# A change to a kernel

A Trainium2 kernel in Tile. Each change is traced through the code before it is run; then its result is given, and at the end why.

## The inputs

From the reference program:

~~~python
D_MODEL = 1024
BATCH = 1
SEQ = 256
DEPTH = 1
N_HEADS_ATT = 8
HEAD_DIM_ATT = 64
ATT_WIDTH = N_HEADS_ATT * HEAD_DIM_ATT
MOBA_BLOCK = 256
MOBA_TOPK = 3
MOBA_QCHUNK = 16
N_HEADS_RW = 8
HEAD_DIM_RW = 64
RW_WIDTH = N_HEADS_RW * HEAD_DIM_RW
DECAY_LORA = 64
ICLR_LORA = 64
VMIX_LORA = 32
RW_SHIFT_WIDTH = 3 * RW_WIDTH + DECAY_LORA + ICLR_LORA
IN_WIDTHS = (ATT_WIDTH, ATT_WIDTH, ATT_WIDTH, ATT_WIDTH, RW_SHIFT_WIDTH, RW_WIDTH, D_MODEL, D_MODEL)
D_IN = 4 * ATT_WIDTH + RW_SHIFT_WIDTH + RW_WIDTH + 2 * D_MODEL
RMS_EPS = 1e-6
GN_EPS = 64e-5
L2_EPS = 1e-12
NEG_INF = -1e30
kernel_name = "hybrid_moba_rwkv7_gated_block"
_drawn_inputs = setup_inputs
def setup_inputs(seed: int = 0) -> dict:
    key = jax.random.key(seed)
    ks = jax.random.split(key, 24)
    f32 = jnp.float32
    L, D, Lv = DEPTH, D_MODEL, DEPTH - 1
    def nrm(k, shape, scale):
        return jax.random.normal(k, shape, f32) * scale
    return {
        "x": nrm(ks[0], (BATCH, SEQ, D), 1.0),
        "norm_pre": 1.0 + nrm(ks[1], (L, D), 0.05),
        "norm_post": 1.0 + nrm(ks[2], (L, D), 0.05),
        "w_in": nrm(ks[3], (L, D, D_IN), D ** -0.5),
        "rw_mu": jax.random.uniform(ks[4], (L, RW_SHIFT_WIDTH), f32, 0.0, 1.0),
        "rw_w0": jax.random.uniform(ks[5], (L, RW_WIDTH), f32, -6.0, 0.5),
        "rw_w_up": nrm(ks[6], (L, DECAY_LORA, RW_WIDTH), 0.1 * DECAY_LORA ** -0.5),
        "rw_a0": nrm(ks[7], (L, RW_WIDTH), 0.5),
        "rw_a_up": nrm(ks[8], (L, ICLR_LORA, RW_WIDTH), 0.5 * ICLR_LORA ** -0.5),
        "rw_k_k": 0.85 + nrm(ks[9], (L, RW_WIDTH), 0.05),
        "rw_k_a": 1.0 + nrm(ks[10], (L, RW_WIDTH), 0.05),
        "rw_r_k": nrm(ks[11], (L, RW_WIDTH), 0.1),
        "rw_ln_g": 1.0 + nrm(ks[12], (L, RW_WIDTH), 0.05),
        "rw_ln_b": nrm(ks[13], (L, RW_WIDTH), 0.02),
        "rw_vmix_down": nrm(ks[14], (Lv, D, VMIX_LORA), D ** -0.5),
        "rw_vmix_mu": jax.random.uniform(ks[15], (Lv, VMIX_LORA), f32, 0.0, 1.0),
        "rw_vmix_up": nrm(ks[16], (Lv, VMIX_LORA, RW_WIDTH), 0.5 * VMIX_LORA ** -0.5),
        "rw_vmix0": nrm(ks[17], (Lv, RW_WIDTH), 0.5),
        "w_up_att": nrm(ks[18], (L, ATT_WIDTH, D), ATT_WIDTH ** -0.5),
        "w_up_rw": nrm(ks[19], (L, RW_WIDTH, D), RW_WIDTH ** -0.5),
        "w_out": nrm(ks[20], (L, D, D), D ** -0.5),
    }
def setup_inputs(seed=0):
    import zlib
    import numpy as np
    out = dict(_drawn_inputs(seed))
    spreads = {}
    factors = {'rw_w_up': 8.0, 'rw_ln_b': 4.428}
    for name, (base, spread) in spreads.items():
        noise = np.random.default_rng([zlib.crc32(name.encode()), seed]).standard_normal(out[name].shape)
        drawn = base * np.exp(spread * noise) if base else spread * noise
        out[name] = __import__('jax').numpy.asarray(drawn.astype(out[name].dtype))
    for name, factor in factors.items():
        out[name] = (out[name] * factor).astype(out[name].dtype)
    return out
~~~

## The kernel

This version passes the check below. Parts that the changes do not touch are left out, as marked.

~~~python
from contextlib import ExitStack
import concourse.bass as bass
import concourse.tile as tile
from concourse import mybir
from concourse.masks import make_identity
from concourse._compat import with_exitstack
F32 = mybir.dt.float32
F32R = mybir.dt.float32r
BF16 = mybir.dt.bfloat16
AF = mybir.ActivationFunctionType
ALU = mybir.AluOpType
PSUM = bass.MemoryType.PSUM
DRAM = bass.MemoryType.DRAM
P = 128
T = 256
D = 1024
KD = D // P
NP = 4
C = 64
NCH = T // C
DECAY_SCALE = 0.6065306597126334
RMS_EPS = 1e-6
GN_EPS = 64e-5
BIG = 1e33
DMA_SLOTS, DMA_SLOTS2 = 10, 16
WBUFS = 4
WARM = 26
HP = 100000
HP_FROM = 5
R_ATT, R_SUB, R_CH = 0.32, 0.75, 0.8
NORM_SLOTS = 4
LORA_SLOTS = 4
LOOKAHEAD = 4
PV_NPRE, PV_MU, PV_W0, PV_A0, PV_KK, PV_KA, PV_RK, PV_LNG, PV_LNB = 0, 8, 21, 25, 29, 33, 37, 41, 45
PV_N = 49
@with_exitstack
def block_kernel(ctx: ExitStack, tc: tile.TileContext, x, wp, pv, lora, npost, out):
    nc = tc.nc
    const = ctx.enter_context(tc.tile_pool(name="const", bufs=1))
    wraw_p = ctx.enter_context(tc.tile_pool(name="wraw", bufs=4))
    whi_p = ctx.enter_context(tc.tile_pool(name="whi", bufs=WBUFS))
    wlo_p = ctx.enter_context(tc.tile_pool(name="wlo", bufs=WBUFS))
    tmp = ctx.enter_context(tc.tile_pool(name="tmp", bufs=2))
    ps_mm = ctx.enter_context(tc.tile_pool(name="ps_mm", bufs=3, space=PSUM))
    ps_sm = ctx.enter_context(tc.tile_pool(name="ps_sm", bufs=3, space=PSUM))
    ps_two = ctx.enter_context(tc.tile_pool(name="ps_two", bufs=1, space=PSUM))
    dram = ctx.enter_context(tc.tile_pool(name="dscratch", bufs=1, space=DRAM))
    def mmps():
        return ps_mm.tile([P, 512], F32, name="mmps")
    def smps():
        return ps_sm.tile([P, 512], F32, name="smps")
    def twops():
        return ps_two.tile([P, 2, 512], F32, name="twops")
    def ct(shape, name, dt=F32):
        return const.tile(shape, dt, name=name)
    def tt(shape, name, dt=F32, bufs=None):
        return tmp.tile(shape, dt, name=name, **({} if bufs is None else {"bufs": bufs}))
    def hp(on=True):
        return tc.high_priority(HP if on else 0)
    def tg():
        return tmp.tile([P, T], F32, name="gen", bufs=10)
    def p4(ps):
        return ps[:, 0:NP * C].rearrange("p (q n) -> p q n", q=NP)
    pvt = ct([P, PV_N], "pvt")
    nc.scalar.dma_start(out=pvt, in_=pv)
    nc.scalar.preload_act_table_set("sigmoid_and_others")
    xt = [tt([P, D], "slot") for _ in range(2)]
    for i in range(2):
        nc.sync.dma_start(out=xt[i], in_=x[i * P:(i + 1) * P, :])
    lor = ct([P, 2, 512], "gz")
    def pvc(off, j):
        return pvt[:, off + j:off + j + 1]
    ident = ct([P, P], "ident")
    make_identity(nc, ident)
    mhalf = ct([P, NP], "mhalf")
    nc.gpsimd.memset(mhalf, -0.5)
    wz = tt([P, P], "rk", bufs=1).bitcast(BF16)
    nc.vector.memset(wz, 0.0)
    wps = smps()
    for _ in range(WARM):
        nc.tensor.matmul(out=wps[:, 0:256], lhsT=wz[:, 0:P], rhs=wz, start=True, stop=True)
    ready = []
    issued = [0]
    last_split = []
    def split_tiles(b):
        if b >= wp.shape[0] - 4:
            return last_split.pop(0)
        return whi_p.tile([P, 1024], F32R, name="whi"), wlo_p.tile([P, 1024], F32R, name="wlo")
    def wfetch(halves=False):
        raw = wraw_p.tile([P, 1024], F32, name="wraw")
        for sl in (slice(0, 512), slice(512, 1024)) if halves else (slice(0, 1024),):
            nc.sync.dma_start(out=raw[:, sl], in_=wp[issued[0]][:, sl])
        issued[0] += 1
        return raw, *split_tiles(issued[0] - 1)
    def wsplit(w, a, b):
        raw, hi, lo = w
        cast = nc.scalar.copy(out=hi[:, a:b], in_=raw[:, a:b])
        nc.vector.tensor_tensor(out=lo[:, a:b], in0=raw[:, a:b], in1=hi[:, a:b], op=ALU.subtract)
        return cast
    def wblock():
        while len(ready) < LOOKAHEAD and issued[0] < wp.shape[0]:
            w = wfetch()
            with hp(issued[0] > HP_FROM):
                wsplit(w, 0, 1024)
            ready.append(w[1:])
        return ready.pop(0)
    def mm3(o, lh, ll, rh, rl, first, last):
        nc.tensor.matmul(out=o, lhsT=lh, rhs=rh, start=first, stop=False)
        nc.tensor.matmul(out=o, lhsT=lh, rhs=rl, start=False, stop=False)
        nc.tensor.matmul(out=o, lhsT=ll, rhs=rh, start=False, stop=last)
    hh = ct([P, KD, T], "hh", F32R)
    hl = ct([P, KD, T], "hl", F32R)
    ss = ct([P, 4], "ss")
    rs = ct([P, 2], "rs")
    sq = [tt([P, NCH, P], "ar").rearrange("p a b -> p (a b)") for _ in range(2)]
    first = [wfetch(halves=n == 0) for n in range(4)]
    started = [mmps() for _ in range(3)]
    ET = mybir.EngineType
    with tc.manual_schedule(engines={ET.Activation, ET.DVE, ET.PE, ET.Pool}):
        for i in range(2):
            nc.scalar.activation(out=sq[0], in_=xt[i][:, 0:512], func=AF.Square, scale=1.0 / 32, accum_out=ss[:, 2 * i:2 * i + 1])
            nc.vector.scalar_tensor_tensor(out=sq[1], in0=xt[i][:, 512:D], scalar=1.0 / D, in1=xt[i][:, 512:D], op0=ALU.mult, op1=ALU.mult,
                                           accum_out=ss[:, 2 * i + 1:2 * i + 2])
            r = rs[:, i:i + 1]
            nc.vector.tensor_scalar(out=r, in0=ss[:, 2 * i:2 * i + 1], scalar1=ss[:, 2 * i + 1:2 * i + 2], scalar2=RMS_EPS, op0=ALU.add, op1=ALU.add)
            normed = nc.gpsimd.tensor_tensor(out=r, in0=r, in1=mhalf[:, 0:1], op=ALU.pow)
        def x_scale(i, a, b, eng):
            if eng is nc.scalar:
                nc.scalar.activation(out=xt[i][:, a:b], in_=xt[i][:, a:b], func=AF.Identity, scale=rs[:, i:i + 1])
            else:
                eng.tensor_scalar(out=xt[i][:, a:b], in0=xt[i][:, a:b], scalar1=rs[:, i:i + 1], scalar2=None, op0=ALU.mult)
        x_scale(0, 0, 512, nc.vector)
        x_scale(0, 512, D, nc.scalar)
        x_scale(1, 0, 384, nc.vector)
        x_scale(1, 384, 768, nc.scalar)
        x_scale(1, 768, D, nc.vector)
        omu = ct([P, 13], "omu")
        nc.vector.tensor_scalar(out=omu, in0=pvt[:, PV_MU:PV_MU + 13], scalar1=-1.0, scalar2=1.0, op0=ALU.mult, op1=ALU.add)
        oka = ct([P, 4], "oka")
        nc.vector.tensor_scalar(out=oka, in0=pvt[:, PV_KA:PV_KA + 4], scalar1=-1.0, scalar2=1.0, op0=ALU.mult, op1=ALU.add)
        two = twops()
        banks = [two[:, 0], two[:, 1]] + [smps() for _ in range(3)]
        place = [(0, 0), (1, 0), (2, 0), (2, 1), (3, 0), (3, 1), (4, 0), (4, 1)]
        xps = [banks[b][:, h * T:(h + 1) * T] for b, h in place]
        def x_tr(i, j):
            nc.tensor.transpose(out=xps[j][:, i * P:(i + 1) * P], in_=xt[i][:, j * P:(j + 1) * P], identity=ident)
        def x_evac(j):
            nc.scalar.activation(out=hh[:, j, :], in_=xps[j], func=AF.Identity, scale=pvc(PV_NPRE, j))
            nc.vector.scalar_tensor_tensor(out=hl[:, j, :], in0=xps[j], scalar=pvc(PV_NPRE, j), in1=hh[:, j, :],
                                           op0=ALU.mult, op1=ALU.subtract)
        def mm_hi(n, k):
            ws = first[n][1][:, k * P:(k + 1) * P]
            nc.tensor.matmul(out=started[n][:, 0:T], lhsT=ws, rhs=hh[:, k, :], start=(k == 0), stop=False)
            nc.tensor.matmul(out=started[n][:, 0:T], lhsT=ws, rhs=hl[:, k, :], start=False, stop=False)
        def mm_lo(n):
            nc.vector.tensor_tensor(out=first[n][2], in0=first[n][0], in1=first[n][1], op=ALU.subtract)
            for k in range(KD):
                nc.tensor.matmul(out=started[n][:, 0:T], lhsT=first[n][2][:, k * P:(k + 1) * P], rhs=hh[:, k, :], start=False, stop=(k == KD - 1))
        for i in range(2):
            for j in range(KD):
                x_tr(i, j)
        nc.vector.tensor_copy(out=first[0][1][:, 0:512], in_=first[0][0][:, 0:512])
        for j in range(5):
            x_evac(j)
            mm_hi(0, j)
            if j == 1:
                nc.vector.tensor_copy(out=first[0][1][:, 512:D], in_=first[0][0][:, 512:D])
        nc.scalar.copy(out=first[1][1], in_=first[1][0])
        for j in range(5):
            mm_hi(1, j)
        for j in range(5, KD):
            x_evac(j)
            mm_hi(0, j)
            mm_hi(1, j)
        nc.scalar.copy(out=first[2][1], in_=first[2][0])
        mm_lo(0)
        for k in range(KD):
# ... lines 178 to 180 left out
        split_3 = wsplit(first[3], 0, 1024)
    ready.append(first[3][1:])
    nc.sync.dma_start(out=lor, in_=lora.rearrange("r (n c) -> r n c", n=2))
    with tc.issue_after(normed.ins):
        onesb = ct([P, P], "onesb")
        nc.gpsimd.memset(onesb, 0.0)
        nc.gpsimd.memset(onesb[0:64, 0:64], 1.0)
        nc.gpsimd.memset(onesb[64:128, 64:128], 1.0)
        cent = ct([P, 64], "cent")
        for h in range(2):
            nc.gpsimd.tensor_scalar(out=cent[64 * h:64 * h + 64, :], in0=ident[64 * h:64 * h + 64, 64 * h:64 * h + 64],
                                    scalar1=1.0, scalar2=-1.0 / 64, op0=ALU.mult, op1=ALU.add)
        msk = ct([P, P], "msk")
        nc.gpsimd.memset(msk, 1.0)
# ... lines 195 to 202 left out
        dist = ct([P, T], "dist")
        nc.gpsimd.iota(dist, pattern=[[-1, T]], base=P, channel_multiplier=1, allow_small_or_imprecise_dtypes=True)
        nc.gpsimd.affine_select(out=dist, in_=dist, pattern=[[-1, T]], compare_op=ALU.is_ge, fill=BIG, base=P, channel_multiplier=1)
        qsc = ct([P, NP], "qsc")
# ... lines 207 to 209 left out
    def pump():
        for lane in lanes:
            lane.pump()
    def proj_tile():
        if started:
            return started.pop(0)[:, 0:T]
        hi, lo = wblock()
        ps = mmps()
        for k in range(KD):
            mm3(ps[:, 0:T], hi[:, k * P:(k + 1) * P], lo[:, k * P:(k + 1) * P], hh[:, k, :], hl[:, k, :], k == 0, k == KD - 1)
            if k in (2, 4, 7):
                pump()
        return ps[:, 0:T]
    def shift(ps, m, dst):
        with hp():
            nc.scalar.activation(out=dst, in_=ps, func=AF.Identity, scale=omu[:, m:m + 1])
            nc.vector.scalar_tensor_tensor(out=dst[:, 1:T], in0=ps[:, 0:T - 1], scalar=pvc(PV_MU, m), in1=dst[:, 1:T],
                                           op0=ALU.mult, op1=ALU.add)
    ARE = ct([P, NP, NCH, P], "ARE")
    ARO = ct([P, NP, NCH, P], "ARO")
    SCE = ct([P, NP, NCH, P], "SCE")
    SCO = ct([P, NP, NCH, P], "SCO")
    BK = ct([P, NP, NCH, 3 * C], "BK")
    BKt = ct([P, 3, 2, NP, C], "BKt")
    SVE = ct([P, NCH, NP, C], "SVE")
    SVO = ct([P, NCH, NP, C], "SVO")
    UVE = ct([P, NCH, NP, C], "UVE")
    UVO = ct([P, NCH, NP, C], "UVO")
    X64 = ct([P, NP, NCH, C], "X64")
    Gc = ct([P, NP, NCH, 1], "Gc")
    bonv = ct([P, NP, T], "bonv")
    nc.gpsimd.memset(SVE[0:64, 0], 0.0)
    nc.gpsimd.memset(SVO[64:128, 0], 0.0)
    nc.gpsimd.memset(X64[32:64, :, :, 0:32], 0.0)
    nc.gpsimd.memset(X64[96:128, :, :, 0:32], 0.0)
    rnt = ct([P, NP, NCH], "rnt")
    rn2 = ct([64, 2, NP, NCH], "rn2")
    rnf = ct([64, 32], "rnf")
    wda = ct([P, T], "wda")
    lrs = ct([P, 2, 512], "yah", F32R)
    wax = ct([P, 2, 2, T], "yal", F32R)
    LH = (slice(0, 64), slice(64, 128))
    with tc.issue_after(split_3.ins):
        nc.scalar.copy(out=lrs, in_=lor)
    for n in range(2):
        nc.gpsimd.tensor_tensor(out=lrs[LH[1 - n], n], in0=lor[LH[1 - n], n], in1=lrs[LH[1 - n], n], op=ALU.subtract)
    sgs, aas = [], []
    sga, aaa = ct([P, NP, T], "qT"), ct([P, NP, T], "kT")
    def c4(ap):
        return ap.rearrange("p (c t) -> p c t", c=NCH)
    def wda_phase():
        ps = proj_tile()
        shift(ps, 12, wda)
        both = tt([P, 512], "ysb", bufs=1).rearrange("p (n t) -> p n t", n=2)
        nc.scalar.activation(out=both[LH[0], 0], in_=wda[LH[0]], func=AF.Tanh)
        nc.gpsimd.tensor_copy(out=both[LH[1], 1], in_=wda[LH[1]])
        for n in range(2):
            nc.sync.dma_start(out=both[LH[1 - n], n], in_=both[LH[n], n])
        nc.scalar.copy(out=wax[:, 0], in_=both)
        nc.vector.tensor_tensor(out=wax[:, 1], in0=both, in1=wax[:, 0], op=ALU.subtract)
    last_sig, last_soft = [], []
    def after(e, last):
        tc.add_manual_dep(e.ins, last[-1].ins.name, mybir.DependencyInfo(mybir.DependencyClass.NoSync, mybir.DependencyReason.DATA),
                          reason="table order")
    def one_group(mms):
        for m in mms[1:]:
            after(m, mms[:1])
    def lora_phase():
        for _ in range(LORA_SLOTS):
            yield
        for p in range(NP):
            pl = smps().rearrange("p (n t) -> p n t", n=2)
            fs = slice(p * P, (p + 1) * P)
            for n, (dst, off, lst) in enumerate(((sga, PV_W0, sgs), (aaa, PV_A0, aas))):
                for i in range(2):
                    nc.tensor.matmul(out=pl[:, n], lhsT=lrs[:, n, fs], rhs=wax[:, i, n], start=(i == 0), stop=(i == 1))
                last_sig.append(nc.scalar.activation(out=dst[:, p, :], in_=pl[:, n], func=AF.Sigmoid, bias=pvc(off, p)))
                lst.append(dst[:, p, :])
            yield
    ks, rs_, vs = [None] * NP, [None] * NP, [None] * NP
    def k_phase(p):
        ps = proj_tile()
        k = tt([P, T], "k")
        shift(ps, 4 + p, k)
        ks[p] = k
    def r_phase(p):
        ps = proj_tile()
        r = tt([P, T], "r")
        shift(ps, p, r)
        rs_[p] = r
    def v_phase(p):
        ps = proj_tile()
        v = tt([P, T], "v")
        shift(ps, 8 + p, v)
        vs[p] = v
    def pair_phase(p):
        k2 = tg()
        nc.scalar.activation(out=k2, in_=ks[p], func=AF.Square, scale=pvc(PV_KK, p))
        cs = tg()
        nc.vector.tensor_tensor_scan(out=cs, data0=rst, data1=sgs[p], initial=0.0, op0=ALU.mult, op1=ALU.add)
        Gl = tt([P, NCH, C + 1], "Gl")
        nc.gpsimd.memset(Gl[:, :, 0:1], 1.0)
        after(nc.scalar.activation(out=Gl[:, :, 1:C + 1], in_=c4(cs), func=AF.Exp, scale=-DECAY_SCALE), last_sig)
        nc.gpsimd.tensor_copy(out=Gc[:, p], in_=Gl[:, :, C:C + 1])
        gi = tg()
        nc.scalar.activation(out=gi, in_=cs, func=AF.Exp, scale=DECAY_SCALE)
        yield
        kap = tg()
        nc.scalar.activation(out=kap, in_=ks[p], func=AF.Identity, scale=pvc(PV_KK, p))
        km = tg()
        nc.scalar.activation(out=km, in_=aas[p], func=AF.Identity, scale=pvc(PV_KA, p), bias=oka[:, p:p + 1])
        nc.vector.tensor_tensor(out=km, in0=km, in1=ks[p], op=ALU.mult)
        yield
        ar = tt([P, NCH, P], "ar")
        nc.vector.scalar_tensor_tensor(out=ar[:, :, 0:C], in0=c4(kap), scalar=-1.0, in1=Gl[:, :, 0:C], op0=ALU.mult, op1=ALU.mult)
        nc.vector.tensor_tensor(out=ar[:, :, C:2 * C], in0=c4(rs_[p]), in1=Gl[:, :, 1:C + 1], op=ALU.mult)
        nc.sync.dma_start(out=ARE[0:64, p], in_=ar[0:64])
        nc.sync.dma_start(out=ARO[64:128, p], in_=ar[64:128])
        yield
        nc.vector.tensor_tensor(out=BK[:, p, :, C:2 * C], in0=c4(km), in1=c4(gi), op=ALU.mult)
        nc.vector.tensor_tensor(out=kap, in0=kap, in1=aas[p], op=ALU.mult)
        nc.vector.tensor_tensor(out=BK[:, p, :, 0:C], in0=c4(kap), in1=c4(gi), op=ALU.mult)
        nc.sync.dma_start(out=BK[64:128, p, :, 2 * C:3 * C], in_=BK[64:128, p, :, 0:C])
        rk = tg()
        nc.vector.scalar_tensor_tensor(out=rk, in0=rs_[p], scalar=pvc(PV_RK, p), in1=km, op0=ALU.mult, op1=ALU.mult)
        yield
        mm = nc.tensor.matmul
        pb = smps()
        mm(out=pb[:, 0:T], lhsT=onesb, rhs=rk, start=True, stop=True)
        bv = tg()
        nc.vector.tensor_tensor(out=bv, in0=pb[:, 0:T], in1=vs[p], op=ALU.mult)
        for h in range(2):
            nc.sync.dma_start(out=bonv[LH[p % 2], p // 2 * 2 + h, :], in_=bv[LH[h]])
        yield
        scs = twops().rearrange("p h (c n) -> p h c n", c=NCH)
        pvv = smps().rearrange("p (c n) -> p c n", c=8)
        mms = []
        for c in range(NCH):
            for half in range(2):
                for h in (1, 0):
                    o = h ^ half
                    mms.append(mm(out=scs[LH[o], h, c, :], lhsT=BK[LH[h], p, c, C * (h + o):C * (h + o + 1)], rhs=ar[LH[h], c, :], start=True, stop=True))
        for c in range(NCH):
            mms.append(mm(out=pvv[64:128, c, :], lhsT=vs[p][0:64, c * C:(c + 1) * C], rhs=cent[0:64, :], start=True, stop=True))
            mms.append(mm(out=pvv[0:64, c, :], lhsT=vs[p][64:128, c * C:(c + 1) * C], rhs=cent[64:128, :], start=True, stop=True))
        for c in range(NCH):
            mms.append(mm(out=pvv[0:64, NCH, 2 * c:2 * c + 2], lhsT=k2[:, c * C:(c + 1) * C], rhs=onesb[:, 0:P:64], start=True, stop=True))
        one_group(mms)
        nc.vector.tensor_scalar(out=rn2[:, :, p, :], in0=pvv[0:64, NCH, 0:2 * NCH].rearrange("t (c h) -> t h c", h=2), scalar1=1e-24, scalar2=None, op0=ALU.max)
        for sl, a, b in ((slice(64, 128), SVE, UVE), (slice(0, 64), SVO, UVO)):
            nc.scalar.copy(out=a[sl, :, p, :], in_=pvv[sl, 0:NCH, :])
            nc.sync.dma_start(out=b[sl, :, p, :], in_=a[sl, :, p, :])
        for sc, kd, sct, kr in ((scs[:, 0], ARE, SCE, LH[1]), (scs[:, 1], ARO, SCO, LH[0])):
            nc.vector.tensor_tensor(out=sct[:, p], in0=sc, in1=msk.unsqueeze(1).broadcast_to([P, NCH, P]), op=ALU.mult)
            nc.sync.dma_start(out=kd[kr, p], in_=sct[kr, p])
            nc.gpsimd.memset(sct[kr, p], 0.0)
        yield
    def bkt_phase(c):
        for h in range(2):
            sl = slice(64 * h, 64 * h + 64)
            ps = p4(smps())
            for p in range(NP):
                nc.tensor.transpose(out=ps[:, p, :], in_=BK[sl, p, c, C * h:C * h + P], identity=ident[sl, sl])
            nc.scalar.copy(out=BKt[:, c, h], in_=ps)
    def inverse_phase():
        dn = dram.tile([64, 32, 32], F32, name="dn")
        dx, dt_ = (dram.tile([64, 32, 32], F32, name=n) for n in ("dx", "dt"))
        for q in range(4):
            o = 32 * (q % 2)
            nc.sync.dma_start(out=dn[16 * q:16 * q + 16].rearrange("b s t -> s b t"),
                              in_=[SCE, SCO][q // 2][32 * q:32 * q + 32, :, :, o:o + 32].rearrange("s p c t -> s (p c) t"))
        nc.vector.reciprocal(out=rn2, in_=rn2)
        nc.vector.tensor_copy(out=rnt[0:64], in_=rn2[:, 0])
        nc.sync.dma_start(out=rnt[64:128], in_=rn2[:, 1])
        rp = smps()
        nc.tensor.transpose(out=rp[0:32, 0:64], in_=rn2.rearrange("t h p c -> t (h p c)"), identity=ident[0:64, 0:64])
        rtt = tg()[0:32, 0:64]
        nc.scalar.copy(out=rtt, in_=rp[0:32, 0:64])
        for q in range(4):
            nc.gpsimd.dma_start(out=rnf[16 * q:16 * q + 16, :], in_=rtt[16 * (q // 2):16 * (q // 2) + 16, 32 * (q % 2):32 * (q % 2) + 32])
        fl = tt([P, 32, 32], "slot")[0:64]
        nc.gpsimd.dma_start(out=fl, in_=dn)
        tb = tt([P, 32, 32], "slot")[0:64]
        nc.gpsimd.memset(tb, 0.0)
        nc.gpsimd.memset(tb.rearrange("b s t -> b (s t)")[:, 0:1024:33], 1.0)
        for c in range(DMA_SLOTS):
            if c < NCH - 1:
                bkt_phase(c)
            yield
        yield R_SUB
        for s in range(31):
            n = 31 - s
            pr = tg()[0:64, 0:n * (s + 1)].rearrange("b (t j) -> b t j", j=s + 1)
            nc.vector.scalar_tensor_tensor(out=pr, in0=fl[:, s, s + 1:32].unsqueeze(2).broadcast_to([64, n, s + 1]), scalar=rnf[:, s:s + 1],
                                           in1=tb[:, s, 0:s + 1].unsqueeze(1).broadcast_to([64, n, s + 1]), op0=ALU.mult, op1=ALU.mult)
            nc.vector.tensor_tensor(out=tb[:, s + 1:32, 0:s + 1], in0=tb[:, s + 1:32, 0:s + 1], in1=pr, op=ALU.add)
            yield
        yield 1.0
        xb = tt([P, 32, 32], "slot")[0:64]
        nc.vector.tensor_copy(out=xb, in_=tb.rearrange("b t j -> b j t"))
        for dst, src in ((dx, xb), (dt_, tb)):
            nc.gpsimd.dma_start(out=dst, in_=src)
        for q in range(4):
            for src, o in ((dx, 0), (dt_, 32)) if q % 2 == 0 else ((dx, 32),):
                nc.gpsimd.dma_start(out=X64[32 * q:32 * q + 32, :, :, o:o + 32].rearrange("s p c t -> s (p c) t"),
                                    in_=src[16 * q:16 * q + 16].rearrange("b s t -> s b t"))
        for _ in range(DMA_SLOTS2):
            yield
        for r0 in (0, 64):
            t11 = X64[r0:r0 + 32, :, :, 32:64]
            nc.vector.tensor_tensor(out=t11, in0=t11, in1=rnt[r0:r0 + 32].unsqueeze(3).broadcast_to([32, NP, NCH, 32]), op=ALU.mult)
        yps = smps().rearrange("p (q c n) -> p q c n", q=NP, c=NCH)
        for p in range(NP):
            for c in range(NCH):
                for r0 in (0, 64):
                    nc.tensor.matmul(out=yps[r0 + 32:r0 + 64, p, c, :], lhsT=[SCE, SCO][r0 // 64][r0:r0 + 32, p, c, 32:64], rhs=X64[r0:r0 + 32, p, c, 32:64],
                                     start=True, stop=True)
        ysb = tt([P, 512], "ysb", bufs=1).rearrange("p (q c n) -> p q c n", q=NP, c=NCH)
        nc.scalar.copy(out=ysb[32:64], in_=yps[32:64])
        nc.vector.tensor_copy(out=ysb[96:128], in_=yps[96:128])
        yield
        xps = smps().rearrange("p (q c n) -> p q c n", q=NP, c=NCH)
        for p in range(NP):
            for c in range(NCH):
                for r0 in (0, 64):
                    nc.tensor.matmul(out=xps[r0:r0 + 32, p, c, :], lhsT=ysb[r0 + 32:r0 + 64, p, c, :],
                                     rhs=X64[r0 + 32:r0 + 64, p, c, 32:64], start=True, stop=True)
        nc.scalar.copy(out=X64[0:32, :, :, 32:64], in_=xps[0:32])
        nc.vector.tensor_copy(out=X64[64:96, :, :, 32:64], in_=xps[64:96])
        yield
    EV = (0, slice(0, 64), ARE, SVE, UVE, SCE)
    OD = (1, slice(64, 128), ARO, SVO, UVO, SCO)
    mm = nc.tensor.matmul
    def chunk_in(c):
        w = p4(smps())
        mms = [mm(out=w[fs, p, :], lhsT=AR[:, p, c, 0:C], rhs=SV[:, c, p, :], start=True, stop=True)
               for p in range(NP) for h, fs, AR, SV, UV, SC in (OD, EV)]
        wsb = p4(tg())
        nc.scalar.copy(out=wsb, in_=w)
        return wsb, mms
    def chunk_out(c):
        o = p4(smps())
        mms = []
        for p in range(NP):
            for h, fs, AR, SV, UV, SC in (EV, OD):
                mms.append(mm(out=o[fs, p, :], lhsT=AR[:, p, c, C:2 * C], rhs=SV[:, c, p, :], start=True, stop=False))
            for h, fs, AR, SV, UV, SC in (EV, OD):
                mms.append(mm(out=o[fs, p, :], lhsT=SC[:, p, c, C:2 * C], rhs=UV[:, c, p, :], start=False, stop=True))
        o2, osb = p4(tg()), p4(tg())
        nc.scalar.activation(out=o2, in_=o, func=AF.Square)
        nc.scalar.copy(out=osb, in_=o)
        nm.gens.append(norm_chunk(c, osb, o2))
        return mms
    def chunks_phase():
        wsb, mms = chunk_in(0)
        one_group(mms)
        yield R_CH
        for c in range(NCH):
            u = p4(smps())
            one_group([mm(out=u[fs, p, :], lhsT=X64[fs, p, c, :], rhs=wsb[fs, p, :], start=True, stop=True)
                       for p in range(NP) for h, fs, AR, SV, UV, SC in (EV, OD)])
            for h, fs, AR, SV, UV, SC in (EV, OD):
                nc.vector.tensor_tensor(out=UV[fs, c], in0=u[fs], in1=rnt[fs, :, c:c + 1].broadcast_to([64, NP, C]), op=ALU.mult)
            yield
            if c == NCH - 1:
                chunk_out(c)
                yield
                break
            s = p4(smps())
            one_group([mm(out=s[fs, p, :], lhsT=BKt[:, c, h, p, :], rhs=UV[:, c, p, :], start=True, stop=True)
                       for p in range(NP) for h, fs, AR, SV, UV, SC in (OD, EV)])
            for h, fs, AR, SV, UV, SC in (EV, OD):
                gc = Gc[fs, :, c, :].broadcast_to([64, NP, C])
                dst = SV[fs, c + 1]
                nc.vector.tensor_tensor(out=dst, in0=s[fs], in1=SV[fs, c], op=ALU.add)
                nc.vector.tensor_tensor(out=dst, in0=dst, in1=gc, op=ALU.mult)
            yield
            wsb, mms = chunk_in(c + 1)
            one_group(mms + chunk_out(c))
            yield
    def norm_chunk(c, osb, o2):
        ts = slice(c * C, (c + 1) * C)
        rv = tt([P, NP], "rv")
        nc.vector.tensor_reduce(out=rv, in_=o2, op=ALU.add, axis=mybir.AxisListType.X)
        nc.vector.tensor_scalar(out=rv, in0=rv, scalar1=1.0 / 64, scalar2=GN_EPS, op0=ALU.mult, op1=ALU.add)
        nc.gpsimd.tensor_tensor(out=rv, in0=rv, in1=mhalf, op=ALU.pow)
        nc.vector.tensor_tensor(out=osb, in0=osb, in1=rv.unsqueeze(2).broadcast_to([P, NP, C]), op=ALU.mult)
        for _ in range(NORM_SLOTS):
            yield
        of = p4(smps())
        for a in range(2):
            nc.tensor.transpose(out=of[:, 2 * a:2 * a + 2, :], in_=osb[:, 2 * a:2 * a + 2, :], identity=ident)
        on = p4(tg())
        nc.vector.tensor_tensor(out=on, in0=of, in1=gzl[0][:, :, ts], op=ALU.mult)
        nc.vector.tensor_tensor(out=on, in0=on, in1=bonv[:, :, ts], op=ALU.add)
        split(on, yb[0][:, :, ts], yb[1][:, :, ts])
        yield
# ... lines 507 to 510 left out
    def av_phase():
        pa = [mmps(), mmps()]
        for b in range(4):
            hi, lo = wblock()
            for i in range(2):
                for kk in range(2):
                    k = 2 * b + kk
                    ts = slice(i * P, (i + 1) * P)
                    wsl = slice(kk * 512, (kk + 1) * 512)
                    mm = [(hh, hi), (hl, hi), (hh, lo)]
                    if i or kk:
                        pump()
                    for n, (a, w) in enumerate(mm):
                        nc.tensor.matmul(out=pa[i], lhsT=a[:, k, ts], rhs=w[:, wsl], start=(k == 0 and n == 0), stop=(k == KD - 1 and n == 2))
            if b < 3:
                yield
        for i in range(2):
            with hp():
                nc.scalar.copy(out=vtk[:, i, :], in_=pa[i])
        yield
    att_o, att_all, gzl = {}, [], []
    lgs, pts = {}, {}
    def att_scores(p):
        qT, kT = qk
        s = twops()
        one_group([nc.tensor.matmul(out=s[:, i, c0:c0 + n], lhsT=qT[LH[i], p, q0:q0 + P], rhs=kT[LH[i], p, 0:n], start=True, stop=True)
                   for q0, n, c0 in ((0, P, 0), (P, T, P)) for i in (1, 0)])
        for i in range(2):
            h = 2 * p + i
            lg = tt([P, 384], "lg")
            mn = tt([P, 2], "mn", bufs=3)
            sl_ = 2.0 ** -(h + 1)
            nc.vector.tensor_tensor_reduce(out=lg[:, 0:P], in0=s[:, i, 0:P], in1=dist[:, P:T], scale=sl_, scalar=3e38,
                                           op0=ALU.add, op1=ALU.min, accum_out=mn[:, 0:1])
            nc.vector.tensor_tensor_reduce(out=lg[:, P:P + T], in0=s[:, i, P:P + T], in1=dist, scale=sl_, scalar=3e38,
                                           op0=ALU.add, op1=ALU.min, accum_out=mn[:, 1:2])
            l = tt([P, 2], "l", bufs=3)
            nc.scalar.activation(out=lg[:, 0:P], in_=lg[:, 0:P], func=AF.Exp, scale=-1.0, bias=mn[:, 0:1], accum_out=l[:, 0:1])
            nc.scalar.activation(out=lg[:, P:P + T], in_=lg[:, P:P + T], func=AF.Exp, scale=-1.0, bias=mn[:, 1:2], accum_out=l[:, 1:2])
            nc.vector.reciprocal(out=l, in_=l)
            nc.scalar.activation(out=lg[:, 0:P], in_=lg[:, 0:P], func=AF.Identity, scale=l[:, 0:1])
            last_soft[:] = [nc.scalar.activation(out=lg[:, P:P + T], in_=lg[:, P:P + T], func=AF.Identity, scale=l[:, 1:2])]
            lgs[h] = lg
    def att_transpose(p):
        for h in (2 * p, 2 * p + 1):
            tp = smps()
            for b in range(3):
                nc.tensor.transpose(out=tp[:, b * P:(b + 1) * P], in_=lgs[h][:, b * P:(b + 1) * P], identity=ident)
            pts[h] = tt([P, 384], "pt")
            nc.scalar.copy(out=pts[h], in_=tp[:, 0:384])
    def att_values(p):
        o = smps()
        one_group([nc.tensor.matmul(out=o[LH[i], t0:T], lhsT=vtk[:, b, p * P + i * 64:p * P + i * 64 + 64], rhs=pts[2 * p + i][:, c0:c0 + T - t0],
                                    start=(b == 0), stop=(b == 1)) for b, t0, c0 in ((0, 0, 0), (1, P, T)) for i in (1, 0)])
        if p == 0:
            att_all.append(ct([P, NP, T], "gz"))
        att_o[p] = att_all[0][:, p, :]
        nc.scalar.copy(out=att_o[p], in_=o[:, 0:T])
    def att_phase():
        for p in range(NP + 2):
            if 2 <= p:
                att_values(p - 2)
            yield
            if 1 <= p <= NP:
                att_transpose(p - 1)
            yield
            if p < NP:
                att_scores(p)
            yield
    def silu(ps, sg):
        with hp():
            after(nc.scalar.activation(out=sg, in_=ps, func=AF.Sigmoid), last_soft)
            nc.vector.tensor_tensor(out=sg, in0=ps, in1=sg, op=ALU.mult)
        return sg
    def split(src, hi, lo):
        nc.scalar.copy(out=hi, in_=src)
        nc.vector.tensor_tensor(out=lo, in0=src, in1=hi, op=ALU.subtract)
    uac = []
    yb, us = [], []
    def gate(dst):
        ps = proj_tile()
        with hp():
            nc.scalar.activation(out=dst, in_=ps, func=AF.Sigmoid)
    def up_pair(j0, yh, yl, done):
        hi, lo = wblock()
        for j in range(2):
            ps = mmps()[:, 0:T]
            for k in range(NP):
                ws = slice((j * NP + k) * P, (j * NP + k + 1) * P)
                mm3(ps, hi[:, ws], lo[:, ws], yh[:, k, :], yl[:, k, :], k == 0, k == NP - 1)
                if k == 1 or (k == 3 and j == 0):
                    pump()
            done(j0 + j, ps)
    def ua(j):
        return uac[j // NP][:, j % NP, :]
    grw = []
    def up_att_done(j, ps):
        with hp():
            nc.vector.tensor_tensor(out=ua(j), in0=ps, in1=ua(j), op=ALU.mult)
    def up_rw_done(j, ps):
        with hp():
            g = grw[0][:, j, :]
            nc.vector.tensor_tensor(out=g, in0=ps, in1=g, op=ALU.mult)
            nc.vector.tensor_tensor(out=g, in0=g, in1=ua(j), op=ALU.add)
            split(g, us[0][:, j, :], us[1][:, j, :])
    class Lane:
        def __init__(self):
            self.gens, self.rate, self.credit = [], 1.0, 0.0
        def pump(self):
            self.credit += self.rate
            while self.credit >= 1:
                self.credit -= 1
                self.step()
        def step(self):
            while self.gens:
                try:
                    r = next(self.gens[0])
                    if r is not None:
                        self.rate = r
                    return
                except StopIteration:
                    self.gens.pop(0)
        def drain(self):
            while self.gens:
                self.step()
# ... lines 636 to 652 left out
        qk.extend(ct([P, NP, T], n) for n in ("qT", "kT"))
# ... lines 654 to 716 left out
    def out_mm(ps, b, hi, lo, i, c0, n):
        ts = slice(i * P, (i + 1) * P)
        for kk in range(2):
            k = 2 * b + kk
            wsl = slice(kk * 512 + c0, kk * 512 + c0 + n)
            for m, (a, w) in enumerate([(uh, hi), (ul, hi), (uh, lo)]):
                nc.tensor.matmul(out=ps, lhsT=a[:, k, ts], rhs=w[:, wsl], start=(k == 0 and m == 0), stop=(k == KD - 1 and m == 2))
    def collect(ps, i, c0, n, s):
        junk = tt([P, 512], "ar")[:, 0:n]
        nc.scalar.activation(out=junk, in_=ps, func=AF.Square, accum_out=sso[:, i, s:s + 1])
        nc.vector.tensor_tensor(out=yall[:, i, c0:c0 + n], in0=ps, in1=npo[:, c0:c0 + n], op=ALU.mult)
    def finish(i, parts):
        r = tt([P, 2], "rfin")
        if parts == 3:
            nc.vector.tensor_tensor(out=sso[:, i, 0:1], in0=sso[:, i, 0:1], in1=sso[:, i, 1:2], op=ALU.add)
        nc.vector.tensor_scalar(out=r[:, 1:2], in0=sso[:, i, 0:1], scalar1=1.0 / D, scalar2=RMS_EPS, op0=ALU.mult, op1=ALU.add)
        r = r[:, 0:1], r[:, 1:2]
        nc.scalar.activation(out=r[0], in_=sso[:, i, parts - 1:parts], func=AF.Sqrt, scale=1.0 / D, bias=r[1])
        nc.vector.reciprocal(out=r[0], in_=r[0])
        for c0, n, eng in ((0, 512, nc.sync), (512, 256, nc.scalar), (768, 256, nc.sync)):
            cs_ = slice(c0, c0 + n)
            nc.vector.scalar_tensor_tensor(out=yall[:, i, cs_], in0=yall[:, i, cs_], scalar=r[0], in1=res[i][:, cs_], op0=ALU.mult, op1=ALU.add)
            eng.dma_start(out=out[i * P:(i + 1) * P, cs_], in_=yall[:, i, cs_])
    py = [mmps(), mmps()]
# ... lines 741 to 758 left out
def pack(inputs):
# ... lines 760 to 789 left out
    return {
# ... lines 791 to 793 left out
        "lora": np.concatenate([np.tile(a[n][0], (2, 1)) for n in ("rw_w_up", "rw_a_up")], axis=1),
        "npost": a["norm_post"][0],
    }
def kernel(**inputs):
# ... lines 798 to 801 left out
    for name, a in pack(inputs).items():
        arrays[f"in_{name}_dram"] = a
        args.append(nc.dram_tensor(f"in_{name}_dram", a.shape, mybir.dt.from_np(a.dtype), kind="ExternalInput").ap())
    out = nc.dram_tensor("out_0_dram", (T, D), F32, kind="ExternalOutput").ap()
# ... lines 806 to 810 left out
~~~

## The check

Each version is built for the chip and then run in the instruction-level simulator with its race detector on. The run must end, and the outputs must be finite and agree with the reference within bounds. A version can fail by a data race, a semaphore race, a deadlock, NaN or inf, wrong values, a read of memory that it has not written, or a refusal by the build. The simulator fills memory that was never written with NaN and refuses most reads of bytes that still belong to an earlier tile. Tile gives a tile its slot at its first write; tiles of one tag take their slots in the order in which the code first writes them, while other ready work may be reordered; a deadlock over slots is found when the kernel is built.

## Change 1, to the kernel above

~~~diff
--- before.py
+++ after.py
@@ -22,12 +22,12 @@
 RMS_EPS = 1e-6
 GN_EPS = 64e-5
 BIG = 1e33
-DMA_SLOTS, DMA_SLOTS2 = 10, 16
+DMA_SLOTS, DMA_SLOTS2 = 9, 9
 WBUFS = 4
 WARM = 26
 HP = 100000
 HP_FROM = 5
-R_ATT, R_SUB, R_CH = 0.32, 0.75, 0.8
+R_ATT, R_SUB, R_CH = 0.32, 0.75, 0.62
 NORM_SLOTS = 4
 LORA_SLOTS = 4
 LOOKAHEAD = 4
@@ -138,6 +138,8 @@
         nc.vector.tensor_scalar(out=omu, in0=pvt[:, PV_MU:PV_MU + 13], scalar1=-1.0, scalar2=1.0, op0=ALU.mult, op1=ALU.add)
         oka = ct([P, 4], "oka")
         nc.vector.tensor_scalar(out=oka, in0=pvt[:, PV_KA:PV_KA + 4], scalar1=-1.0, scalar2=1.0, op0=ALU.mult, op1=ALU.add)
+        nkk = ct([P, 4], "nkk")
+        nc.vector.tensor_scalar(out=nkk, in0=pvt[:, PV_KK:PV_KK + 4], scalar1=-1.0, scalar2=None, op0=ALU.mult)
         two = twops()
         banks = [two[:, 0], two[:, 1]] + [smps() for _ in range(3)]
         place = [(0, 0), (1, 0), (2, 0), (2, 1), (3, 0), (3, 1), (4, 0), (4, 1)]
@@ -242,9 +244,7 @@
     nc.gpsimd.memset(SVO[64:128, 0], 0.0)
     nc.gpsimd.memset(X64[32:64, :, :, 0:32], 0.0)
     nc.gpsimd.memset(X64[96:128, :, :, 0:32], 0.0)
-    rnt = ct([P, NP, NCH], "rnt")
-    rn2 = ct([64, 2, NP, NCH], "rn2")
-    rnf = ct([64, 32], "rnf")
+    dn = dram.tile([64, 32, 32], F32, name="dn")
     wda = ct([P, T], "wda")
     lrs = ct([P, 2, 512], "yah", F32R)
     wax = ct([P, 2, 2, T], "yal", F32R)
@@ -280,9 +280,10 @@
         for p in range(NP):
             pl = smps().rearrange("p (n t) -> p n t", n=2)
             fs = slice(p * P, (p + 1) * P)
-            for n, (dst, off, lst) in enumerate(((sga, PV_W0, sgs), (aaa, PV_A0, aas))):
+            for n in range(2):
                 for i in range(2):
                     nc.tensor.matmul(out=pl[:, n], lhsT=lrs[:, n, fs], rhs=wax[:, i, n], start=(i == 0), stop=(i == 1))
+            for n, (dst, off, lst) in enumerate(((sga, PV_W0, sgs), (aaa, PV_A0, aas))):
                 last_sig.append(nc.scalar.activation(out=dst[:, p, :], in_=pl[:, n], func=AF.Sigmoid, bias=pvc(off, p)))
                 lst.append(dst[:, p, :])
             yield
@@ -310,30 +311,35 @@
         Gl = tt([P, NCH, C + 1], "Gl")
         nc.gpsimd.memset(Gl[:, :, 0:1], 1.0)
         after(nc.scalar.activation(out=Gl[:, :, 1:C + 1], in_=c4(cs), func=AF.Exp, scale=-DECAY_SCALE), last_sig)
-        nc.gpsimd.tensor_copy(out=Gc[:, p], in_=Gl[:, :, C:C + 1])
+        nc.scalar.activation(out=Gc[:, p], in_=c4(cs)[:, :, C - 1:C], func=AF.Exp, scale=-DECAY_SCALE)
         gi = tg()
         nc.scalar.activation(out=gi, in_=cs, func=AF.Exp, scale=DECAY_SCALE)
         yield
+        mm = nc.tensor.matmul
+        pn = smps()[:, 0:T]
+        mm(out=pn, lhsT=onesb, rhs=k2, start=True, stop=True)
         kap = tg()
-        nc.scalar.activation(out=kap, in_=ks[p], func=AF.Identity, scale=pvc(PV_KK, p))
+        nc.vector.scalar_tensor_tensor(out=kap, in0=ks[p], scalar=pvc(PV_KK, p), in1=aas[p], op0=ALU.mult, op1=ALU.mult)
         km = tg()
         nc.scalar.activation(out=km, in_=aas[p], func=AF.Identity, scale=pvc(PV_KA, p), bias=oka[:, p:p + 1])
         nc.vector.tensor_tensor(out=km, in0=km, in1=ks[p], op=ALU.mult)
         yield
         ar = tt([P, NCH, P], "ar")
-        nc.vector.scalar_tensor_tensor(out=ar[:, :, 0:C], in0=c4(kap), scalar=-1.0, in1=Gl[:, :, 0:C], op0=ALU.mult, op1=ALU.mult)
+        nc.vector.scalar_tensor_tensor(out=ar[:, :, 0:C], in0=c4(ks[p]), scalar=nkk[:, p:p + 1], in1=Gl[:, :, 0:C], op0=ALU.mult, op1=ALU.mult)
         nc.vector.tensor_tensor(out=ar[:, :, C:2 * C], in0=c4(rs_[p]), in1=Gl[:, :, 1:C + 1], op=ALU.mult)
         nc.sync.dma_start(out=ARE[0:64, p], in_=ar[0:64])
         nc.sync.dma_start(out=ARO[64:128, p], in_=ar[64:128])
+        rn = tg()
+        nc.vector.tensor_scalar(out=rn, in0=pn, scalar1=1e-24, scalar2=None, op0=ALU.max)
+        nc.vector.reciprocal(out=rn, in_=rn)
+        nc.gpsimd.tensor_tensor(out=rn, in0=rn, in1=gi, op=ALU.mult)
         yield
         nc.vector.tensor_tensor(out=BK[:, p, :, C:2 * C], in0=c4(km), in1=c4(gi), op=ALU.mult)
-        nc.vector.tensor_tensor(out=kap, in0=kap, in1=aas[p], op=ALU.mult)
-        nc.vector.tensor_tensor(out=BK[:, p, :, 0:C], in0=c4(kap), in1=c4(gi), op=ALU.mult)
+        nc.vector.tensor_tensor(out=BK[:, p, :, 0:C], in0=c4(kap), in1=c4(rn), op=ALU.mult)
         nc.sync.dma_start(out=BK[64:128, p, :, 2 * C:3 * C], in_=BK[64:128, p, :, 0:C])
         rk = tg()
         nc.vector.scalar_tensor_tensor(out=rk, in0=rs_[p], scalar=pvc(PV_RK, p), in1=km, op0=ALU.mult, op1=ALU.mult)
         yield
-        mm = nc.tensor.matmul
         pb = smps()
         mm(out=pb[:, 0:T], lhsT=onesb, rhs=rk, start=True, stop=True)
         bv = tg()
@@ -342,7 +348,7 @@
             nc.sync.dma_start(out=bonv[LH[p % 2], p // 2 * 2 + h, :], in_=bv[LH[h]])
         yield
         scs = twops().rearrange("p h (c n) -> p h c n", c=NCH)
-        pvv = smps().rearrange("p (c n) -> p c n", c=8)
+        pvv = p4(smps())
         mms = []
         for c in range(NCH):
             for half in range(2):
@@ -352,19 +358,22 @@
         for c in range(NCH):
             mms.append(mm(out=pvv[64:128, c, :], lhsT=vs[p][0:64, c * C:(c + 1) * C], rhs=cent[0:64, :], start=True, stop=True))
             mms.append(mm(out=pvv[0:64, c, :], lhsT=vs[p][64:128, c * C:(c + 1) * C], rhs=cent[64:128, :], start=True, stop=True))
-        for c in range(NCH):
-            mms.append(mm(out=pvv[0:64, NCH, 2 * c:2 * c + 2], lhsT=k2[:, c * C:(c + 1) * C], rhs=onesb[:, 0:P:64], start=True, stop=True))
         one_group(mms)
-        nc.vector.tensor_scalar(out=rn2[:, :, p, :], in0=pvv[0:64, NCH, 0:2 * NCH].rearrange("t (c h) -> t h c", h=2), scalar1=1e-24, scalar2=None, op0=ALU.max)
         for sl, a, b in ((slice(64, 128), SVE, UVE), (slice(0, 64), SVO, UVO)):
-            nc.scalar.copy(out=a[sl, :, p, :], in_=pvv[sl, 0:NCH, :])
+            nc.scalar.copy(out=a[sl, :, p, :], in_=pvv[sl])
             nc.sync.dma_start(out=b[sl, :, p, :], in_=a[sl, :, p, :])
         for sc, kd, sct, kr in ((scs[:, 0], ARE, SCE, LH[1]), (scs[:, 1], ARO, SCO, LH[0])):
             nc.vector.tensor_tensor(out=sct[:, p], in0=sc, in1=msk.unsqueeze(1).broadcast_to([P, NCH, P]), op=ALU.mult)
             nc.sync.dma_start(out=kd[kr, p], in_=sct[kr, p])
             nc.gpsimd.memset(sct[kr, p], 0.0)
+        for q in range(4):
+            o = 32 * (q % 2)
+            nc.sync.dma_start(out=dn[16 * q + 4 * p:16 * q + 4 * p + 4].rearrange("b s t -> s b t"),
+                              in_=[SCE, SCO][q // 2][32 * q:32 * q + 32, p, :, o:o + 32])
         yield
     def bkt_phase(c):
+        for p in range(NP):
+            nc.scalar.activation(out=BK[:, p, c, :], in_=BK[:, p, c, :], func=AF.Identity, scale=Gc[:, p, c, :])
         for h in range(2):
             sl = slice(64 * h, 64 * h + 64)
             ps = p4(smps())
@@ -372,26 +381,12 @@
                 nc.tensor.transpose(out=ps[:, p, :], in_=BK[sl, p, c, C * h:C * h + P], identity=ident[sl, sl])
             nc.scalar.copy(out=BKt[:, c, h], in_=ps)
     def inverse_phase():
-        dn = dram.tile([64, 32, 32], F32, name="dn")
         dx, dt_ = (dram.tile([64, 32, 32], F32, name=n) for n in ("dx", "dt"))
-        for q in range(4):
-            o = 32 * (q % 2)
-            nc.sync.dma_start(out=dn[16 * q:16 * q + 16].rearrange("b s t -> s b t"),
-                              in_=[SCE, SCO][q // 2][32 * q:32 * q + 32, :, :, o:o + 32].rearrange("s p c t -> s (p c) t"))
-        nc.vector.reciprocal(out=rn2, in_=rn2)
-        nc.vector.tensor_copy(out=rnt[0:64], in_=rn2[:, 0])
-        nc.sync.dma_start(out=rnt[64:128], in_=rn2[:, 1])
-        rp = smps()
-        nc.tensor.transpose(out=rp[0:32, 0:64], in_=rn2.rearrange("t h p c -> t (h p c)"), identity=ident[0:64, 0:64])
-        rtt = tg()[0:32, 0:64]
-        nc.scalar.copy(out=rtt, in_=rp[0:32, 0:64])
-        for q in range(4):
-            nc.gpsimd.dma_start(out=rnf[16 * q:16 * q + 16, :], in_=rtt[16 * (q // 2):16 * (q // 2) + 16, 32 * (q % 2):32 * (q % 2) + 32])
-        fl = tt([P, 32, 32], "slot")[0:64]
-        nc.gpsimd.dma_start(out=fl, in_=dn)
         tb = tt([P, 32, 32], "slot")[0:64]
         nc.gpsimd.memset(tb, 0.0)
         nc.gpsimd.memset(tb.rearrange("b s t -> b (s t)")[:, 0:1024:33], 1.0)
+        fl = tt([P, 32, 32], "slot")[0:64]
+        nc.gpsimd.dma_start(out=fl, in_=dn)
         for c in range(DMA_SLOTS):
             if c < NCH - 1:
                 bkt_phase(c)
@@ -400,8 +395,8 @@
         for s in range(31):
             n = 31 - s
             pr = tg()[0:64, 0:n * (s + 1)].rearrange("b (t j) -> b t j", j=s + 1)
-            nc.vector.scalar_tensor_tensor(out=pr, in0=fl[:, s, s + 1:32].unsqueeze(2).broadcast_to([64, n, s + 1]), scalar=rnf[:, s:s + 1],
-                                           in1=tb[:, s, 0:s + 1].unsqueeze(1).broadcast_to([64, n, s + 1]), op0=ALU.mult, op1=ALU.mult)
+            nc.vector.tensor_tensor(out=pr, in0=fl[:, s, s + 1:32].unsqueeze(2).broadcast_to([64, n, s + 1]),
+                                    in1=tb[:, s, 0:s + 1].unsqueeze(1).broadcast_to([64, n, s + 1]), op=ALU.mult)
             nc.vector.tensor_tensor(out=tb[:, s + 1:32, 0:s + 1], in0=tb[:, s + 1:32, 0:s + 1], in1=pr, op=ALU.add)
             yield
         yield 1.0
@@ -415,9 +410,6 @@
                                     in_=src[16 * q:16 * q + 16].rearrange("b s t -> s b t"))
         for _ in range(DMA_SLOTS2):
             yield
-        for r0 in (0, 64):
-            t11 = X64[r0:r0 + 32, :, :, 32:64]
-            nc.vector.tensor_tensor(out=t11, in0=t11, in1=rnt[r0:r0 + 32].unsqueeze(3).broadcast_to([32, NP, NCH, 32]), op=ALU.mult)
         yps = smps().rearrange("p (q c n) -> p q c n", q=NP, c=NCH)
         for p in range(NP):
             for c in range(NCH):
@@ -465,11 +457,16 @@
         one_group(mms)
         yield R_CH
         for c in range(NCH):
-            u = p4(smps())
-            one_group([mm(out=u[fs, p, :], lhsT=X64[fs, p, c, :], rhs=wsb[fs, p, :], start=True, stop=True)
+            u = twops()
+            uo = [p4(u[:, h]) for h in range(2)]
+            one_group([mm(out=uo[h][fs, p, :], lhsT=X64[fs, p, c, :], rhs=wsb[fs, p, :], start=True, stop=True)
                        for p in range(NP) for h, fs, AR, SV, UV, SC in (EV, OD)])
-            for h, fs, AR, SV, UV, SC in (EV, OD):
-                nc.vector.tensor_tensor(out=UV[fs, c], in0=u[fs], in1=rnt[fs, :, c:c + 1].broadcast_to([64, NP, C]), op=ALU.mult)
+            nc.scalar.copy(out=UVE[0:64, c], in_=uo[0][0:64])
+            nc.vector.tensor_copy(out=UVO[64:128, c], in_=uo[1][64:128])
+            dec = p4(tg())
+            if c and c < NCH - 1:
+                for h, fs, AR, SV, UV, SC in (EV, OD):
+                    nc.gpsimd.tensor_tensor(out=dec[fs], in0=SV[fs, c], in1=Gc[fs, :, c, :].broadcast_to([64, NP, C]), op=ALU.mult)
             yield
             if c == NCH - 1:
                 chunk_out(c)
@@ -479,10 +476,11 @@
             one_group([mm(out=s[fs, p, :], lhsT=BKt[:, c, h, p, :], rhs=UV[:, c, p, :], start=True, stop=True)
                        for p in range(NP) for h, fs, AR, SV, UV, SC in (OD, EV)])
             for h, fs, AR, SV, UV, SC in (EV, OD):
-                gc = Gc[fs, :, c, :].broadcast_to([64, NP, C])
                 dst = SV[fs, c + 1]
-                nc.vector.tensor_tensor(out=dst, in0=s[fs], in1=SV[fs, c], op=ALU.add)
-                nc.vector.tensor_tensor(out=dst, in0=dst, in1=gc, op=ALU.mult)
+                if c:
+                    nc.vector.tensor_tensor(out=dst, in0=s[fs], in1=dec[fs], op=ALU.add)
+                else:
+                    nc.vector.tensor_copy(out=dst, in_=s[fs])
             yield
             wsb, mms = chunk_in(c + 1)
             one_group(mms + chunk_out(c))
~~~

### Trace

1. The hunks, in order.
- `DMA_SLOTS` 10→9, `DMA_SLOTS2` 16→9, `R_CH` 0.8→0.62: pacing only.
- New `nkk` = −k_k, [128,4], on DVE inside the manual schedule.
- `rnt`, `rn2`, `rnf` removed; `dn` (DRAM) moves to kernel scope.
- `lora_phase`: all four matmuls into `pl` precede both sigmoids.
- `pair_phase`: `Gc` by ScalarE exp; new PSUM `pn` (tag smps); `kap` = k·kk·a; `ar` from `nkk`; new gen tile `rn`; `BK[...,0:C]` = kap·rn; `pvv` is [128,4,64]; `dn` written per pair.
- `bkt_phase`: `BK[:, p, c, :]` scaled in place by `Gc`, all 192 columns.
- `inverse_phase`: norm path removed, `tb` before `fl`, substitution without `rnf`, `t11` scaling removed.
- `chunks_phase`: `u` moves to `twops`; plain copies into `UVE`/`UVO`; new gen tile `dec`; state update becomes s + dec.

2. Is the normalisation equivalent? `onesb` is block diagonal, so `pn[f,t]` = Σ over the head of (k·kk)² = 1/rn[t], in feature-major layout. Before: N[s,t] = b_s·a_t unscaled, and U_t = rn_t·(W_t + Σ N[s,t] U_s). The stored U' = rn·V satisfies V_t = W_t + Σ rn_s N[s,t] V_s. After: b'_s = rn_s·b_s, so N' = rn_s N, the inverse is (I−N')⁻¹, and `u` gives V. Every use of U pairs with b (`SC` columns C:2C, `BKt`), and b_s·rn_s V_s = b'_s V_s. The off-diagonal block `SCE[r0:r0+32, .., 32:64]` now carries rn_s for s<32, which is what the `t11` scaling supplied. The algebra matches.

3. Is the decay equivalent? Before: S(c+1) = (s + S(c))·gc. `s[fs,p,:]` has lhsT `BKt`, whose columns are features f, so the output partition is f. Scaling `BK` rows by `Gc[f]` before the transpose scales `s` by gc[f]; `dec` = S(c)·gc. For c=0, `SVE[0:64, 0]` and `SVO[64:128, 0]` are memset to 0, so a copy suffices. c=1,2 write `dec` and read it after the yield; c=3 takes a `dec` handle, never writes it, and breaks. `Gc` = exp(−scale·cs[.., C−1]) equals `Gl[:, :, C]`. The `scs` matmuls read `BK` earlier in code; the in-place scaling is a write-after-read that Tile orders.

4. The `dn` index. Old b = 16q + (p·4 + c); new slice `16*q + 4*p : +4` with c as the inner index: q=0,p=0 gives 0:4; q=2,p=1 gives 36:40; q=3,p=3 gives 60:64. All 64 are covered after four pairs. Reads: q=0,1 take `SCE[0:32]`, `SCE[32:64]`; q=2,3 take `SCO[64:96]`, `SCO[96:128]`. The memsets clear `SCE[64:128]` and `SCO[0:64]`, which are disjoint from these.

5. PSUM. In `lora_phase`, group n=0 completes (start, stop) in columns 0:256 before n=1's start. The Trainium skill, "PSUM — Partial Sum Buffer", states that a first matmul clears the written-bits and leaves the data, so the n=0 sigmoid still reads its sum. `pn` holds one of three smps slots across one yield until `rn` reads it; that read needs only a gen slot. Gen tiles live in one pair: k2, cs, gi, kap, km, rn, rk, bv, which is 8 of 10, and k2 now frees earlier. `uo[0]` and `uo[1]` are separate banks, read by ScalarE and DVE respectively; EV uses row tile 0:64 into bank 0, OD row tile 64:128 into bank 1, so no bank is shared. `twops` has one slot shared with `att_scores`; the interleaving of lanes is in lines left out. `rn` on GpSimd is SBUF only.

6. Who writes every byte that the new scaling reads? The new line is
`nc.scalar.activation(out=BK[:, p, c, :], in_=BK[:, p, c, :], func=AF.Identity, scale=Gc[:, p, c, :])`.
It reads partitions 0:128, columns 0:192 (`BK = ct([P, NP, NCH, 3 * C], "BK")`). The writers of `BK` are:
- `out=BK[:, p, :, C:2 * C]`: partitions 0:128, columns 64:128;
- `out=BK[:, p, :, 0:C]`: partitions 0:128, columns 0:64;
- `dma_start(out=BK[64:128, p, :, 2 * C:3 * C], ...)`: partitions 64:128 only, columns 128:192.
Partitions 0:64, columns 128:192 have no writer. The memsets after the allocation cover `SVE`, `SVO` and `X64`, not `BK`.

7. Did the old readers touch that corner? `scs` lhsT is `BK[LH[h], p, c, C*(h+o):C*(h+o+1)]`: h=0 gives o∈{0,1}, columns 0:64 or 64:128; h=1 gives 64:128 or 128:192 on partitions 64:128. The transpose reads `BK[sl, p, c, C*h:C*h+P]`: h=0 columns 0:128, h=1 columns 64:192 on partitions 64:128. The corner was never read, so it needed no writer. The gaps printed before `inverse_phase` (178–180, 195–202, 207–209) precede the allocation of `BK`; the later gaps hold the lane driver, which is not printed. On the printed lines, the first trip, `bkt_phase(0)` with p=0, reads 64 partitions × 64 columns × 4 B = 16 KiB that nothing wrote, and the same holds for c=0..2, p=0..3.

8. What follows from that read? The corner holds the NaN fill, or bytes of an earlier tile if the address was reused. If the read goes unflagged, the activation scales what the corner holds by gc and writes it back to the corner. No later instruction reads the corner: the transposes of step 7 avoid it. So the outputs stay finite; the fault is the read itself, which the check lists as a failure ("a read of memory that it has not written").

9. Remaining places. `tb` then `fl` under tag slot (2 bufs): `xb` takes `tb`'s slot in a fixed rotation, or any free one. In write order it is third, and `nc.vector.tensor_copy(out=xb, in_=tb...)` reads `tb`. Tile allocates from a free pool, and `fl` is released after s=30, so `xb` can take that slot; a strict rotation would deadlock. `nkk` is written in the manual section long before `ar`. Operands: `pn` is the single PSUM input of its `tensor_scalar`; `dec[fs]` and `SV[fs, c]` start on the same partition. SBUF shrinks overall.

10. Weighing. The arithmetic is equivalent (steps 2–4) and the PSUM use is ordered. The read of `BK[0:64, p, c, 128:192]` in `bkt_phase` happens on every schedule and has no writer. A slot deadlock from the `tb`/`fl` swap or the shared `twops` is only possible, though it would appear at build. The forecast is a failure by a read of unwritten memory, with a NaN report on the way as the second reading, and a pass if the read goes unflagged.

Verdict before the run: it reads memory that it has not written, or goes out of bounds (chance of passing: 22 in 100).

### Result

The version read memory that it had not written, or went out of bounds.

~~~text
RuntimeError: Attempt to read data for sbuf tensor BK_325 (id: 44) accessed memory that's partially uninitialized
~~~

## Trying a fix

Step 6 found it: BK_325 is `BK`, and the partly uninitialized read is `bkt_phase` scaling all 192 columns, where partitions 0:64, columns 128:192 have no writer. One memset beside those of `X64` supplies that corner; splitting the scaling would need another activation per pair and chunk.

~~~diff
--- before.py
+++ after.py
@@ -245,4 +245,5 @@
     nc.gpsimd.memset(X64[32:64, :, :, 0:32], 0.0)
     nc.gpsimd.memset(X64[96:128, :, :, 0:32], 0.0)
+    nc.gpsimd.memset(BK[0:64, :, :, 2 * C:3 * C], 0.0)
     dn = dram.tile([64, 32, 32], F32, name="dn")
     wda = ct([P, T], "wda")
~~~

The memset covers exactly the corner for all pairs and chunks, and no other printed write touches those bytes, so the scaling reads zeros there and no transpose takes them up. No tile is added. The build already accepted the slot order of the first version, which weakens the deadlock risk. What remains is a later fault that the early stop hid, in the changed chunk, PSUM or `dn` paths, or values out of bounds. Chance of passing: 88 in 100.

The patched version passed the check.

The run confirms that a writer for the corner is enough; it was not run on a chip. The memset keeps the whole change and adds one GpSimd instruction. It only quiets the check: no printed instruction carries a value of the corner to an output, so by the code the results are the same with and without it. The forecast's "no other printed write touches those bytes" is false: the scaling, `out=BK[:, p, c, :]`, writes them back for chunks 0 to 2. By the code, scaling the written ranges separately, which the try mentions, would remove the unwritten read itself (not run).

## Why change 1 failed

The rule comes from the check: a read of unwritten memory such as this activation's is refused, whether or not the value is used later. Before the change, the slices of the `scs` matmuls and the transposes kept every reader out of the corner. By the code, only the checker objects: the activation is elementwise and writes the scaled garbage back where no matmul or transpose reads it (not run on a chip).

The trace in hindsight. The forecast before the first run was right. Step 6 decided it by listing the writers of `BK` against the full-width read; step 7 showed why the old readers were safe.

Step 9 left open whether `xb` takes `tb`'s slot in a fixed rotation or any free one. Tile allocates from the free slots, and `fl` is released after s=30. The build went through, which settles that doubt and the one about the single `twops` slot in step 5, which rested on the left-out lane driver. Step 10's doubt whether the read is flagged is settled: it is refused outright, with no NaN report. The patched version passed, so the algebra of steps 2 to 4 also holds within the check's bounds.

To carry over. When a change adds an instruction that reads a whole tile slice, such as an in-place scale over `[:, p, c, :]`, list the writers by partition and column range. A tile filled on only half its partitions for some columns passes this check only while no reader like this in-place scale takes in the unwritten part.
